# A change to a kernel

A Trainium2 kernel in Tile. Each change is traced through the code before it is run; then its result is given, and at the end why.

## The inputs

From the reference program:

~~~python
D_MODEL = 1024
BATCH = 1
SEQ = 512
DEPTH = 1
GRID_W = 64
HEAD_DIM = 64
A_HEADS = D_MODEL // (2 * HEAD_DIM)
A_KV_HEADS = A_HEADS // 4
A_WINDOW = 128
A_BLOCK = 128
B_HEADS = D_MODEL // (2 * HEAD_DIM)
B_KH_MAX = 8
B_KW = 16
D_FF = 4 * D_MODEL
EPS = 1e-6
A_WIDTH = A_HEADS * HEAD_DIM
A_KV_WIDTH = A_KV_HEADS * HEAD_DIM
B_WIDTH = B_HEADS * HEAD_DIM
IN_WIDTH = A_WIDTH + 2 * A_KV_WIDTH + 3 * B_WIDTH + 2 * D_MODEL
DEPTH_2 = 2
N_HEADS = D_MODEL // 128
QK_NOPE_DIM = 64
QK_ROPE_DIM = 32
QK_HEAD_DIM = QK_NOPE_DIM + QK_ROPE_DIM
V_HEAD_DIM = 64
ATTN_WIDTH = N_HEADS * V_HEAD_DIM
Q_LORA_RANK = D_MODEL // 4
KV_LORA_RANK = D_MODEL // 4
ROPE_THETA = 10000.0
Q_BLOCK = 128
FOURIER_WIDTH = D_MODEL // 2
FOURIER_GROUP_DIM = 128
N_FOURIER_GROUPS = FOURIER_WIDTH // FOURIER_GROUP_DIM
N_BRANCHES = 2
NORM_EPS = 1e-6
IN_WIDTH_2 = (Q_LORA_RANK + KV_LORA_RANK + QK_ROPE_DIM + ATTN_WIDTH
            + 2 * FOURIER_WIDTH + N_BRANCHES * D_MODEL)
def setup_inputs(seed=0):
    out = dict(first_inputs(seed))
    for name, value in second_inputs(seed + 1).items():
        if name != "x":
            out[name + "_2"] = value
    return out
def setup_inputs(seed=0):
    import zlib
    import numpy as np
    out = dict(_drawn_inputs(seed))
    spreads = {}
    factors = {'norm_mix': 8.0,
     'b_gate': 8.0,
     'sink': 8.0,
     'rpb': 6.852,
     'norm_mlp': 3.139,
     'norm_final': 2.822,
     'norm_g_2': 4.31,
     'q_latent_g_2': 8.0,
     'kv_latent_g_2': 8.0,
     'w_uq_2': 3.374,
     'q_head_g_2': 8.0,
     'k_head_g_2': 8.0,
     'b_merge_2': 8.0}
    for name, (base, spread) in spreads.items():
        noise = np.random.default_rng([zlib.crc32(name.encode()), seed]).standard_normal(out[name].shape)
        drawn = base * np.exp(spread * noise) if base else spread * noise
        out[name] = __import__('jax').numpy.asarray(drawn.astype(out[name].dtype))
    for name, factor in factors.items():
        out[name] = (out[name] * factor).astype(out[name].dtype)
    return out
~~~

## The kernel

This version passes the check below. Parts that the changes do not touch are left out, as marked.

~~~python
from collections import deque
import numpy as np
import concourse.bass as bass
import concourse.tile as tile
from concourse import mybir
F32 = mybir.dt.float32
F32R = mybir.dt.float32r
I32 = mybir.dt.int32
AF = mybir.ActivationFunctionType
ALU = mybir.AluOpType
AX = mybir.AxisListType
S, D = 512, 1024
EPS = 1e-6
NEG = -1e30
NSLOT = 20
def _r(a, n):
    return np.arange(a, a + n)
def plan():
    u = []
    def add(key, name, layer, rows, cols):
        u.append((key, name, layer, rows, cols))
    def win1(key, cols):
        add(key, "w_in", 0, _r(0, 1024), cols)
    def heads_a(base, p):
        return np.concatenate([_r(base + 64 * p, 64), _r(base + 64 * (p + 4), 64)])
    win1("kA", _r(512, 128))
    win1("vA", _r(640, 128))
    for p in range(4):
        win1(f"qA{p}", heads_a(0, p))
# ... lines 30 to 37 stand in the diff
        add(f"pA{jj}", "w_proj_a", 0, rows_a, _r(256 * jj, 256))
    for jj in range(4):
        win1(f"gB{2 * jj}", _r(3328 + 256 * jj, 128))
        add(f"pB{jj}", "w_proj_b", 0, _r(0, 512), _r(256 * jj, 256))
        win1(f"gB{2 * jj + 1}", _r(3328 + 256 * jj + 128, 128))
    for j in range(8):
        add(f"wo{j}", "w_out", 0, _r(0, 1024), _r(128 * j, 128))
    for h in range(2):
        for f in range(16):
            add(f"up{h}_{f}", "w_up", 0, _r(0, 1024), _r(2048 * h + 128 * f, 128))
        for j in range(8):
            for e in range(2):
                add(f"dn{h}_{j}_{e}", "w_down", 0, _r(2048 * h + 1024 * e, 1024), _r(128 * j, 128))
    for l in range(2):
        L = f"L{l}"
        def win2(key, c0, n=128, r0=0, nr=1024):
            add(L + key, "w_in_2", l, _r(r0, nr), _r(c0, n))
# ... lines 55 to 61 left out
        kn = np.concatenate([_r(128 * h, 64) for h in range(8)])
        add(L + "kn", "w_ukv_2", l, _r(0, 256), kn)
        add(L + "q0", "w_uq_2", l, _r(0, 256), _r(0, 384))
        add(L + "vv", "w_ukv_2", l, _r(0, 256), kn + 64)
        add(L + "q1", "w_uq_2", l, _r(0, 256), _r(384, 384))
# ... lines 67 to 72 left out
        for g0, nm, w in ((2080, "a", "w_attn_proj_2"), (3104, "f", "w_fourier_proj_2")):
# ... lines 74 to 80 left out
def unit_cols(u):
    key, name, layer, rows, cols = u
# ... lines 83 to 97 left out
class Kern:
# ... lines 99 to 105 left out
        self.raw, self.hl = {}, {}
        self.n_dma = self.n_split = 0
        self.cur = -1
    def act(self, out, in_, func=AF.Copy, scale=1.0, bias=None, accum=None):
        kw = {}
        if bias is not None:
            kw["bias"] = bias
        if accum is not None:
            kw["accum_out"] = accum
        self.nc.scalar.activation(out=out, in_=in_, func=func, scale=scale, **kw)
    def tt(self, out, a, b, op, eng=None):
        (eng or self.nc.vector).tensor_tensor(out=out, in0=a, in1=b, op=op)
    def ts(self, out, a, s1, op0, s2=None, op1=None, eng=None):
        kw = {} if op1 is None else {"op1": op1}
        (eng or self.nc.vector).tensor_scalar(out=out, in0=a, scalar1=s1, scalar2=s2, op0=op0, **kw)
    def stt(self, out, a, s, b, op0, op1):
        self.nc.vector.scalar_tensor_tensor(out=out, in0=a, scalar=s, in1=b, op0=op0, op1=op1)
    def mm3(self, ps, w, x, start, stop, **kw):
        (wh, wl), (xh, xl) = w, x
        mm = self.nc.tensor.matmul
        mm(ps, lhsT=wh, rhs=xh, start=start, stop=False, **kw)
        mm(ps, lhsT=wh, rhs=xl, start=False, stop=False, **kw)
        mm(ps, lhsT=wl, rhs=xh, start=False, stop=stop, **kw)
    def split(self, hi, lo, src, scale=None, eng=None):
        if scale is None:
            self.act(hi, src)
            self.tt(lo, src, hi.bitcast(F32), ALU.subtract, eng)
        else:
            self.act(hi, src, scale=scale)
            self.stt(lo, src, scale, hi.bitcast(F32), ALU.mult, ALU.subtract)
    def attach(self, gen, main_ns, n_steps):
        self.finish_side()
        self.side, self.credit = gen, 0.0
        self.spacing = main_ns / max(n_steps, 1)
# ... lines 140 to 154 left out
            t = self.wraw.tile([128, 1024], F32, name="wraw", tag="wraw")
# ... lines 156 to 159 left out
    def emit_split(self, upto):
        while self.n_split < min(upto, len(self.units)):
# ... lines 162 to 165 left out
            raw = self.raw.pop(i)
# ... lines 167 to 181 left out
    def slot(self, base=False):
        s = next(x for x in self.free if not base or any(x is r for r in self.R))
        self.free = deque(x for x in self.free if x is not s)
        return s
    def give(self, *slots):
        self.free.extend(slots)
    def tmp(self):
        return self.tmps.tile([128, 512], F32, name="tmp", tag="tmp")
    def ps(self, tag):
        return self.psum[tag].tile([128, 512], F32, name="ps_" + tag, tag=tag)
    def gcol(self, name, i=0, n=1):
        c = GC[name][0] + i
        return self.gv[:, c:c + n]
# ... lines 195 to 204 left out
    def transposes(self, ps, srcs, m=128):
        for i, s in enumerate(srcs):
            self.nc.tensor.transpose(ps[0:m, 128 * i:128 * i + 128], s, self.ident)
# ... lines 208 to 212 left out
    def rsqrt(self, out, v, n):
        y, a = self.nw[:, 0, 0:n], self.nw[:, 1, 0:n]
        self.ts(y.bitcast(I32), v.bitcast(I32), -0.5, ALU.mult, 1597463007.0, ALU.add)
        for i in range(3):
            self.tt(a, y, y, ALU.mult)
            self.stt(a, a, -0.5, v, ALU.mult, ALU.mult)
            self.stt(out if i == 2 else y, a, 1.5, y, ALU.add, ALU.mult)
    def bcast(self, dst, r4):
        ps = self.ps("t")
        for t in range(4):
            self.nc.tensor.matmul(
                ps[:, 128 * t:128 * t + 128], lhsT=r4[:, t:t + 1].to_broadcast([128, 128]),
                rhs=self.ident, start=True, stop=True, skip_group_check=True)
        self.act(dst, ps)
    def small(self, name, n):
        return self.sm.tile([128, n], F32, name=name)
    def run(self):
        tc, nc = self.tc, self.nc
        from contextlib import ExitStack
        with ExitStack() as st:
            def pool(name, bufs, **kw):
                return st.enter_context(tc.tile_pool(name=name, bufs=bufs, **kw))
            cst = pool("cst", 1)
            self.sm = pool("sm", 1)
            self.raw_bufs = 2
            self.wraw = pool("wraw", self.raw_bufs)
# ... lines 239 to 241 left out
            self.psum = {
                "mm": pool("ps_mm", 3, space=P), "s": pool("ps_s", 2, space=P),
                "t": pool("ps_t", 2, space=P), "pv": pool("ps_pv", 1, space=P),
# ... lines 245 to 247 left out
            self.ident = cst.tile([128, 128], F32, name="ident")
            self.gv = cst.tile([128, NG], F32, name="gv")
            self.rope = cst.tile([128, 2, 4, 32], F32, name="rope")
            self.ones = cst.tile([128, 2], F32, name="ones")
            self.nw = cst.tile([128, 2, 32], F32, name="nw")
            self.cd = cst.tile([128, 2, 256], F32R, name="cd")
# ... lines 254 to 260 stand in the diff
            nc.vector.memset(self.ones, 1.0)
            with tc.tile_pool(name="p0", bufs=1) as p0:
                self.start(p0)
            with tc.tile_pool(name="p1", bufs=1) as p1:
                self.block1(p1)
            with tc.tile_pool(name="pm", bufs=1) as pm:
                extra = [pm.tile([128, 2, 512], F32R, name=f"M{i}") for i in range(6)]
                self.give(*extra)
                self.mlp()
                self.free = deque(x for x in self.free if all(x is not e for e in extra))
            with tc.tile_pool(name="p2", bufs=1) as p2:
                self.alloc2(p2)
                for l in range(2):
                    self.layer(l)
    def start(self, p0):
# ... lines 276 to 283 stand in the diff
            if t == 1:
                nc.sync.dma_start(out=self.gv, in_=self.d["gv"])
                self.emit_dma(1)
        self.emit_dma(2)
        self.xg = [self.slot() for _ in range(8)]
# ... lines 289 to 323 stand in the diff
                    x = self.xg[kk]
                    self.mm3(self.first[k][:, cols], (wt[:, 0, c:c + 128], wt[:, 1, c:c + 128]),
                             (x[:, 0, cols], x[:, 1, cols]), kk == 0, kk == 7, skip_group_check=True)
        self.cur = 2
        nc.sync.dma_start(out=self.rope, in_=self.d["rope"])
        for j in range(4, 8):
            nc.sync.dma_start(out=self.xsp[j], in_=self.A[j])
        self.ts(self.bgh, self.gv[:, GC["bg"][0]:GC["bg"][0] + 48], 0.5, ALU.mult)
    def block1(self, p1):
        nc = self.nc
        xg = self.xg
        self.PT = [p1.tile([128, 2, 1536], F32R, name=f"PT{i}") for i in range(2)]
        self.SP = [p1.tile([128, 1280], F32, name=f"SP{i}") for i in range(2)]
# ... lines 337 to 344 stand in the diff
            wt = self.w(key)
# ... lines 346 to 378 stand in the diff
            self.act(v[:, :, :, 0:64], src)
            self.tt(v[:, :, :, 64:128], src, v[:, :, :, 0:64].bitcast(F32), ALU.subtract)
            return s
# ... lines 382 to 388 stand in the diff
        def run_a():
            for p in range(4):
                yield from self.pair1(0, p, qA[p], kA, vA)
            self.give(kA, vA)
            for p in range(4):
                qB, kB, vB = kvB[p]
# ... lines 395 to 408 stand in the diff
        for jj in range(4):
            wt = self.w(f"pA{jj}")
            for e in range(2):
                ps = self.ps("mm")
                self.mtile2(ps, wt, e, qA)
                a = self.MA[2 * jj + e]
                self.stt(a, a, 1.0, ps, ALU.add, ALU.mult)
            self.w_after()
        self.give(*qA)
        yB = [q for q, _, _ in kvB]
# ... lines 419 to 425 stand in the diff
        self.give(*m)
    def load_bias(self, n):
        if n < 16:
            self.nc.sync.dma_start(out=self.BI[n % 2], in_=self.d["bias"][n])
# ... lines 430 to 439 stand in the diff
            g = self.n_head + h
            if i == 0:
# ... lines 442 to 452 stand in the diff
            nc.vector.tensor_tensor_reduce(
                out=o, in0=ps[:, 0:w], in1=bi[:, boff[i]:boff[i] + w], scale=1.0,
                scalar=sink if br == 0 else -3e38, op0=ALU.add, op1=ALU.max,
                accum_out=st[:, i:i + 1])
            self.ts(st[:, 4 + i:5 + i], st[:, i:i + 1], -1.0, ALU.mult)
            self.act(o, o, AF.Exp, bias=st[:, 4 + i:5 + i], accum=st[:, 8 + i:9 + i])
            l = st[:, 8 + i:9 + i]
            if br == 0:
                self.act(st[:, 12 + i:13 + i], st[:, 4 + i:5 + i], AF.Exp, bias=sink)
                self.tt(st[:, 16 + i:17 + i], l, st[:, 12 + i:13 + i], ALU.add)
                l = st[:, 16 + i:17 + i]
            nc.vector.reciprocal(out=st[:, 20 + i:21 + i], in_=l)
            self.ts(o, o, st[:, 20 + i:21 + i], ALU.mult)
        def T(n):
# ... lines 467 to 515 stand in the diff
        m = []
        for jj in range(4):
            pw = None
            for e in range(2):
                j = 2 * jj + e
                wt = self.w(f"{gk}{j}")
                ps = self.ps("mm")
                self.mtile(ps, wt, 0, xg, 8)
                th = self.tmp()
                if scaled:
                    self.tt(th, ps, self.rb, ALU.mult)
                    self.act(th, th, AF.Tanh, scale=0.5, bias=bias[:, b0 + j:b0 + j + 1])
                else:
                    self.act(th, ps, AF.Tanh, scale=0.5, bias=bias[:, b0 + j:b0 + j + 1])
                if e == 0:
                    self.w_after()
                    pw = self.w(f"{pk}{jj}")
                if callable(y):
                    y = y()
                ps = self.ps("mm")
                self.mtile2(ps, pw, e, y)
                if final:
                    t2 = self.tmp()
                    self.stt(t2, th, 1.0, ps, ALU.add, ALU.mult)
                    self.tt(t2, t2, self.MA[j], ALU.add, nc.gpsimd)
                    s = self.slot()
                    self.split(s[:, 0, :], s[:, 1, :], t2, eng=nc.gpsimd)
                    m.append(s)
                else:
                    self.stt(self.MA[j], th, 1.0, ps, ALU.add, ALU.mult)
                self.w_after()
        return m
# ... lines 548 to 566 left out
    def w_out(self, L, scale, m, gain, last, resident):
# ... lines 568 to 570 left out
        xg = []
        for j in range(8):
            wt = self.w(f"{L}wo{j}")
# ... lines 574 to 582 left out
        self.xg = xg
    def finals(self, j):
        nc = self.nc
        ps = self.ps("t")
# ... lines 587 to 595 left out
    def mlp(self):
        nc = self.nc
        xg = self.xg
        r2 = self.small("r2", 4)
        for h in range(2):
            us = []
            for f in range(16):
                wt = self.w(f"up{h}_{f}")
                ps = self.ps("mm")
                self.mtile(ps, wt, 0, xg, 8)
                if h == 0 and f == 0:
                    pss = self.ps("s")
# ... lines 608 to 627 left out
            for j in range(8):
                ps = self.ps("mm")
                for e in range(2):
                    wt = self.w(f"dn{h}_{j}_{e}")
# ... lines 632 to 646 left out
        self.xg = nxt
    def alloc2(self, p2):
# ... lines 649 to 658 left out
        raw = self.tmps.tile([128, 512], F32, name="tmp", tag="tmp")
# ... lines 660 to 666 left out
    def layer(self, l):
# ... lines 668 to 672 left out
        L = f"L{l}"
        xg = self.xg
        G1, G2 = ("mm", "mm", "mm", "pv"), ("s", "s", "t", "t")
        r1, a1 = self.small(f"r1_{l + 1}", 4), self.small(f"a1_{l}", 4)
# ... lines 677 to 688 left out
        def natural(keys, nks, ncol, xs, tags):
            pss = [self.ps(t) for t in tags]
            k0, tot = 0, sum(nks)
            for key, nk in zip(keys, nks):
                wt = self.w(L + key)
                for k in range(nk):
                    c = k * ncol
                    for t in range(4):
                        x = xs[k0 + k]
                        ts_ = slice(128 * t, 128 * t + 128)
# ... lines 699 to 714 left out
        pss = self.ps("mm")
# ... lines 716 to 744 left out
        def uf(i):
            wt = self.w(L + f"uf{i}")
# ... lines 747 to 757 left out
        for src, g in ((qnf, f"kl_{l}"), (knf, f"ql_{l}")):
# ... lines 759 to 775 left out
        def nat2(key, ncol, cs, tags):
            wt = self.w(L + key)
            pss = [self.ps(t) for t in tags]
            for t in range(4):
                ts_ = slice(128 * t, 128 * t + 128)
# ... lines 781 to 786 left out
        for t in range(4):
            src = pk[t].rearrange("p (h d) -> p h d", h=8)
# ... lines 789 to 791 left out
            nc.vector.tensor_reduce(out=v4(hk)[:, :, t], in_=sq.rearrange("p (h d) -> p h d", h=8),
                                    axis=AX.X, op=ALU.add)
        self.w_after()
        def q_half(e, tags):
            pq = nat2(f"q{e}", 384, cqT, tags)
            for t in range(4):
# ... lines 798 to 800 left out
                nc.vector.tensor_reduce(
                    out=v4(hq)[:, 4 * e:4 * e + 4, t], in_=sq[:, 0:384].rearrange("p (h d) -> p h d", h=4),
                    axis=AX.X, op=ALU.add)
# ... lines 804 to 827 left out
        pv = nat2("vv", 512, ckvT, G1)
        V, vslots = [], []
        for t in range(4):
            s = self.slot()
            v = s.rearrange("p a b -> p (a b)").rearrange("p (h d) -> p h d", h=8)
            src = pv[t].rearrange("p (h d) -> p h d", h=8)
# ... lines 834 to 842 left out
        self.ts(hq, hq, 96.0 ** -0.5, ALU.mult)
        self.give(*cT)
        save_x(4, 8)
        zA, zF = self.A[4:8], self.A[0:4]
        def silu(key, dst):
            wt = self.w(L + key)
            ps = self.ps("mm")
            self.mtile(ps, wt, 0, xg, 8)
            t, th = self.tmp(), self.tmp()
            self.tt(t, ps, self.rb, ALU.mult)
            self.act(th, t, AF.Tanh, scale=0.5)
            self.stt(dst, th, 1.0, t, ALU.add, ALU.mult)
            self.w_after()
        self.oz = []
        self.attach(self.heads2(l, V, v4(hq), zA, prep), 11 * 5200, 8 * 4 * 2 + 8 * 4 + 6)
        for i in range(4):
            silu(f"za{i}", zA[i])
# ... lines 860 to 862 left out
        for i in range(4):
            silu(f"zf{i}", zF[i])
        bias = self.bgh[:, 16 + 16 * l:32 + 16 * l]
        fz = []
        phase = []
        def o_z():
            self.finish_side()
            self.give(*vslots)
# ... lines 871 to 878 stand in the diff
        def f_z():
            self.finish_side()
            phase[0].__exit__(None, None, None)
            return fz
        m = self.gates(L + "gf", L + "pf", f_z, xg, bias, 8, True, True)
        self.give(*fz)
# ... lines 885 to 948 stand in the diff
        def qk(h, which):
            src = self.qn if which == "q" else self.kn
            ps = self.ps("t")
            self.transposes(ps, [src[:, t, h, :] for t in range(4)], 96)
            s = self.slot()
            self.split(s[0:96, 0, :], s[0:96, 1, :], ps[0:96, :], self.gcol(f"{which}h_{l}")[0:96, :])
            sl[which, h] = s
        def Smm(n):
# ... lines 957 to 960 left out
            c = slice(128 * i, 128 * i + 128)
            self.mm3(ps, (q[0:96, 0, c], q[0:96, 1, c]), (k[0:96, 0, :], k[0:96, 1, :]), True, True)
            P = self.P[n % 4]
            r = rq[:, h, i:i + 1]
            nc.vector.tensor_reduce(out=st[:, i, 0:1], in_=ps, axis=AX.X, op=ALU.max, negate=True)
            self.tt(st[:, i, 1:2], st[:, i, 0:1], r, ALU.mult)
            self.act(P, ps, AF.Exp, scale=r, bias=st[:, i, 1:2], accum=st[:, i, 2:3])
            nc.vector.reciprocal(out=st[:, i, 3:4], in_=st[:, i, 2:3])
            self.ts(P, P, st[:, i, 3:4], ALU.mult)
            if i == 3:
                self.give(sl.pop(("q", h)), sl.pop(("k", h)))
        PTs = {}
        def T(n):
            h, i = divmod(n, 4)
            if i % 2 == 0:
                PTs[n // 2] = (self.slot(), self.slot())
            pt = PTs[n // 2]
            ps = self.ps("t")
            P = self.P[n % 4]
            self.transposes(ps, [P[:, 128 * j:128 * j + 128] for j in range(4)])
            src = ps.rearrange("p (j q) -> p j q", j=4)
            d = [x.rearrange("p a b -> p (a b)").rearrange("p (j q) -> p j q", j=4)
                 [:, :, 128 * (i % 2):128 * (i % 2) + 128] for x in pt]
            self.split(d[0], d[1], src)
        pvs = {}
        o32 = {}
        def PV(n2):
            h, half = divmod(n2, 2)
            if half == 0:
                pvs[h] = self.ps("pv")
            ps = pvs[h]
            pt = PTs.pop(n2)
            for j in range(4):
                for e in range(2):
                    x = pt[e].rearrange("p a b -> p (a b)")
                    nc.tensor.matmul(
                        ps[:, 256 * half:256 * half + 256], lhsT=V[j][:, h, :],
                        rhs=x[:, 256 * j:256 * j + 256], start=(j == 0 and e == 0),
                        stop=(j == 3 and e == 1), skip_group_check=True)
            self.give(*pt)
            if half == 0:
                return
            s = h % 2
            if s == 0:
                o32[h // 2] = self.o32[(h // 2) % 2]
            o = o32[h // 2]
            a, b = slice(64 * s, 64 * s + 64), slice(64 - 64 * s, 128 - 64 * s)
            t = self.tmp()
            self.act(t[a, :], ps[b, :])
            self.tt(o[a, :], ps[a, :], t[a, :], ALU.add)
        self.o32 = self.sq
# ... lines 1012 to 1020 stand in the diff
        qk(0, "k")
        yield
        for n in range(32 + 4):
            if n < 32:
                h, i = divmod(n, 4)
# ... lines 1026 to 1028 left out
                yield
                if i == 1 and h < 7:
                    qk(h + 1, "q")
                    yield
                if i == 2 and h < 7:
                    qk(h + 1, "k")
                    yield
            if 2 <= n < 34:
                T(n - 2)
                yield
            if n >= 4 and n % 2 == 0:
                n2 = (n - 4) // 2
                PV(n2)
                yield
                if n2 % 4 == 3:
                    fin(n2 // 4)
# ... lines 1045 to 1057 stand in the diff
    half = 16
    inv = np.float32(10000.0) ** (-np.arange(half, dtype=np.float32) / np.float32(half))
    ang = (pos.astype(np.float32)[:, None] * inv[None, :]).astype(np.float32).astype(np.float64)
    cos, sin = np.cos(ang), np.sin(ang)
    ct = np.concatenate([cos, cos], axis=1)
    sn = np.concatenate([-sin, sin], axis=1)
    rope = np.stack([ct, sn], axis=0).reshape(2, 4, 128, 32).transpose(2, 0, 1, 3)
    out["rope"] = np.ascontiguousarray(rope.astype(np.float32))
    out["ident"] = np.eye(128, dtype=np.float32)
# ... lines 1067 to 1082 stand in the diff
        dr = rk[None, :] - rq[:, None] + 7
        dc = np.clip(ck[None, :] - cq[:, None] + 15, 0, 30)
        for h in range(8):
            b[8 + h, :, off:off + w] = np.where(ok, rpb[h][dr, dc], np.float32(NEG))
    out = b[[0, 4, 1, 5, 2, 6, 3, 7] + list(range(8, 16))]
    return np.ascontiguousarray(out)
def _gains(I):
    g = np.ones((128, NG), np.float32)
# ... lines 1091 to 1093 left out
    cols = lambda a: np.asarray(a).reshape(-1, 128).T
    put("g1", cols(I["norm_mix"][0]))
    put("gm", cols(I["norm_mlp"][0]))
    put("gf", cols(I["norm_final"]))
    put("bg", cols(I["b_gate"][0]))
    put("sink", np.broadcast_to(I["sink"][0], (128, 8)))
    for l in range(2):
        put(f"g2_{l}", cols(I["norm_g_2"][l]))
        put(f"ql_{l}", cols(I["q_latent_g_2"][l]))
        put(f"kl_{l}", cols(I["kv_latent_g_2"][l]))
        put(f"bm_{l}", cols(I["b_merge_2"][l].reshape(-1)))
        for nm, src in (("q", I["q_head_g_2"][l]), ("k", I["k_head_g_2"][l])):
            g[0:64, GC[f"{nm}h_{l}"][0]] = src[0:64]
            r = np.asarray(src)[64:96]
            put(f"{nm}r_{l}", np.broadcast_to(np.concatenate([r, r[16:32], r[0:16]]), (128, 64)))
    return g
def arrays(I):
    t = _tables()
    us = plan()
    wall = np.zeros((len(us), 128, 1024), np.float32)
    for i, u in enumerate(us):
        key, name, layer, rows, cols = u
        w = I[name][layer][rows][:, cols]
        nk, nc_ = len(rows) // 128, len(cols)
        wall[i, :, 0:nk * nc_] = w.reshape(nk, 128, nc_).transpose(1, 0, 2).reshape(128, nk * nc_)
# ... lines 1119 to 1125 stand in the diff
def kernel(**inputs):
    import concourse.bacc as bacc
    from concourse.bass_utils import run_bass_kernel_spmd
    arr = arrays({k: np.asarray(v) for k, v in inputs.items()})
    nc = bacc.Bacc("TRN2", target_bir_lowering=False, num_devices=1)
    ins = {k: nc.dram_tensor(f"in_{k}", a.shape, mybir.dt.from_np(a.dtype), kind="ExternalInput").ap()
           for k, a in arr.items()}
    out = nc.dram_tensor("out", [S, D], F32, kind="ExternalOutput").ap()
# ... lines 1134 to 1136 left out
    return r.results[0]["out"].reshape(1, S, D)
~~~

## The check

Each version is built for the chip and then run in the instruction-level simulator with its race detector on. The run must end, and the outputs must be finite and agree with the reference within bounds. A version can fail by a data race, a semaphore race, a deadlock, NaN or inf, wrong values, a read of memory that it has not written, or a refusal by the build. The simulator fills memory that was never written with NaN and refuses most reads of bytes that still belong to an earlier tile. Tile gives a tile its slot at its first write; tiles of one tag take their slots in the order in which the code first writes them, while other ready work may be reordered; a deadlock over slots is found when the kernel is built. The race detector takes semaphore waits and drains, with what follows from them, as order. Queue order serves between TensorE's matmuls and transposes, except in the row-tile case below; on another engine it does not order a compute instruction's write after an earlier compute instruction's read, whatever the distance. It also counts as data races, when nothing orders them, two engines on one PSUM bank and 32-partition quadrant, reads included; two matmuls from different row tiles of one tiling mode into one bank and quadrant; and two Pool instructions in which different Q7 cores both read or both write the same 16 partitions, the cores being counted from each operand's start partition. A wait on an engine's compute instruction covers its earlier compute instructions. Most reads of SBUF or PSUM bytes last written under another tensor's name are refused, padding included.

## Change 1, to the kernel above

~~~diff
--- before.py
+++ after.py
@@ -30,8 +30,8 @@
     for j in range(8):
         win1(f"gA{j}", _r(2304 + 128 * j, 128))
     for p in range(4):
+        win1(f"vB{p}", _r(1792 + 128 * p, 128))
         win1(f"kB{p}", _r(1280 + 128 * p, 128))
-        win1(f"vB{p}", _r(1792 + 128 * p, 128))
         win1(f"qB{p}", _r(768 + 128 * p, 128))
     rows_a = np.concatenate([heads_a(0, p) for p in range(4)])
     for jj in range(4):
@@ -254,7 +254,8 @@
             self.bgh = cst.tile([128, 48], F32, name="bgh")
             self.rb = cst.tile([128, 512], F32, name="rb")
             self.ssum = [cst.tile([128, 512], F32, name=f"ssum{i}") for i in range(2)]
-            self.A = [cst.tile([128, 512], F32, name=f"A{i}") for i in range(12)]
+            self.AA = cst.tile([128, 12, 512], F32, name="AA")
+            self.A = [self.AA[:, i, :] for i in range(12)]
             self.R = [cst.tile([128, 2, 512], F32R, name=f"R{i}") for i in range(NSLOT)]
             self.MA = self.A[4:12]
             self.free = deque(self.R)
@@ -276,8 +277,7 @@
         nc = self.nc
         xn = [p0.tile([128, 1024], F32, name=f"xn{t}") for t in range(4)]
         junk = p0.tile([128, 1024], F32, name="junk")
-        ssq, r1, mh = self.small("ssq0", 4), self.small("r1_0", 4), self.small("mh", 2)
-        nc.vector.memset(mh, -0.5)
+        ssq, r1 = self.small("ssq0", 4), self.small("r1_0", 4)
         nc.sync.dma_start(out=self.ident, in_=self.d["ident"])
         for t in range(4):
             nc.sync.dma_start(out=xn[t], in_=self.d["x"][128 * t:128 * t + 128, :])
@@ -289,35 +289,29 @@
         keys = ("kA", "vA", "qA0")
         self.first = {k: self.ps("mm") for k in keys}
         for hf in range(2):
-            c2, cols = slice(2 * hf, 2 * hf + 2), slice(256 * hf, 256 * hf + 256)
-            for t in (2 * hf, 2 * hf + 1):
-                self.act(junk, xn[t], AF.Square, accum=ssq[:, t:t + 1])
-            self.ts(r1[:, c2], ssq[:, c2], 1.0 / D, ALU.mult, EPS, ALU.add)
-            self.tt(r1[:, c2], r1[:, c2], mh, ALU.pow, nc.gpsimd)
+            cols = slice(256 * hf, 256 * hf + 256)
             pss = [self.ps(t) for t in ("s", "s", "t", "t")]
             for t in range(2):
                 for j in range(8):
                     c = 256 * (j % 2) + 128 * t
                     nc.tensor.transpose(pss[j // 2][:, c:c + 128], xn[2 * hf + t][:, 128 * j:128 * j + 128], self.ident)
-            pb = self.ps("pv")
-            for t in range(2):
-                nc.tensor.matmul(
-                    pb[:, 128 * t:128 * t + 128], lhsT=r1[:, 2 * hf + t:2 * hf + t + 1].to_broadcast([128, 128]),
-                    rhs=self.ident, start=True, stop=True, skip_group_check=True)
-            self.act(self.rb[:, cols], pb[:, 0:256])
             if hf == 0:
                 self.emit_split(1)
             for j in range(8):
                 ps = pss[j // 2][:, 256 * (j % 2):256 * (j % 2) + 256]
-                h = self.tmp()[:, 0:256]
                 s = self.xg[j]
-                self.stt(h, ps, self.gcol("g1", j), self.rb[:, cols], ALU.mult, ALU.mult)
-                self.split(s[:, 0, cols], s[:, 1, cols], h, eng=nc.gpsimd if j % 2 else None)
+                self.split(s[:, 0, cols], s[:, 1, cols], ps, self.gcol("g1", j))
                 if j % 2:
-                    for jj in (j - 1, j):
-                        self.act(self.A[jj][:, cols], pss[j // 2][:, 256 * (jj % 2):256 * (jj % 2) + 256])
+                    self.act(self.AA[:, j - 1:j + 1, cols], pss[j // 2].rearrange("p (j c) -> p j c", j=2))
             self.emit_split(3)
+            for t in (2 * hf, 2 * hf + 1):
+                self.act(junk, xn[t], AF.Square, accum=ssq[:, t:t + 1])
+            if hf == 1:
+                self.ts(r1, ssq, 1.0 / D, ALU.mult, EPS, ALU.add)
+                self.rsqrt(r1, r1, 4)
             for i, k in enumerate(keys):
+                if hf == 1 and i == 2:
+                    self.bcast(self.rb, r1)
                 wt = self.hl[i]
                 for kk in range(8):
                     c = 128 * kk
@@ -337,8 +331,8 @@
         self.BI = [p1.tile([128, 896], F32, name=f"BI{i}") for i in range(2)]
         self.st1 = [p1.tile([128, 24], F32, name=f"st1_{i}") for i in range(2)]
         self.n_head = 0
-        perm_src = lambda ps: ps.rearrange("p (r b c) -> p b r c", r=8, b=4)
-        perm_dst = lambda t: t.rearrange("p (b r c) -> p b r c", r=8, b=4)
+        by_col = lambda t: t.rearrange("p (r c) -> p c r", r=8)
+        flat_col = lambda t: t.rearrange("p (c r) -> p c r", r=8)
         def proj(key):
             if key in self.first:
                 return self.first.pop(key)
@@ -346,33 +340,33 @@
             ps = self.ps("mm")
             self.mtile(ps, wt, 0, xg, 8)
             return ps
+        def scaled(key, scale, perm):
+            ps = proj(key)
+            t = self.tmp()
+            if perm:
+                self.stt(flat_col(t), by_col(ps), scale, by_col(self.rb), ALU.mult, ALU.mult)
+            else:
+                self.stt(t, ps, scale, self.rb, ALU.mult, ALU.mult)
+            return t
         def qk(key, scale, perm):
-            ps = proj(key)
+            t = scaled(key, scale, perm)
             s = self.slot()
-            hi, lo, src = s[:, 0, :], s[:, 1, :], ps
-            if perm:
-                hi, lo, src = perm_dst(hi), perm_dst(lo), perm_src(ps)
-            self.act(hi, src, scale=scale)
-            if scale == 1.0:
-                self.tt(lo, src, hi.bitcast(F32), ALU.subtract)
-            elif perm:
-                t = self.tmp()
-                tv = perm_dst(t)
-                self.ts(tv, src, scale, ALU.mult)
-                self.tt(s[:, 1, :], t, s[:, 0, :].bitcast(F32), ALU.subtract, nc.gpsimd)
-            else:
-                self.stt(lo, src, scale, hi.bitcast(F32), ALU.mult, ALU.subtract)
+            self.split(s[:, 0, :], s[:, 1, :], t, eng=nc.gpsimd)
             self.w_after()
             return s
         def vstack(key, perm):
-            ps = proj(key)
-            t = self.tmp()
-            self.act(perm_dst(t) if perm else t, perm_src(ps) if perm else ps)
+            t = scaled(key, 1.0, perm)
             self.w_after()
             return t
-        def vstack2(t):
+        def vstack2(t, perm):
             pt = self.ps("t")
-            self.transposes(pt, [t[:, 128 * b:128 * b + 128] for b in range(4)])
+            if perm:
+                ends = self.tmp()[:, 0:128]
+                nc.vector.tensor_copy(out=ends[:, 0:64], in_=t[:, 448:512])
+                nc.vector.tensor_copy(out=ends[:, 64:128], in_=t[:, 0:64])
+                self.transposes(pt, [ends] + [t[:, c:c + 128] for c in (64, 192, 320)])
+            else:
+                self.transposes(pt, [t[:, 128 * b:128 * b + 128] for b in range(4)])
             s = self.slot()
             v = s.rearrange("p a b -> p (a b)").rearrange("p (j h d) -> p j h d", j=4, h=2)
             src = pt.rearrange("p (j h d) -> p j h d", j=4, h=2)
@@ -382,7 +376,7 @@
         kA = qk("kA", 1.0, False)
         vt = vstack("vA", False)
         qA = [qk("qA0", 0.125, False)]
-        vA = vstack2(vt)
+        vA = vstack2(vt, False)
         self.load_bias(0)
         qA += [qk(f"qA{p}", 0.125, False) for p in range(1, 4)]
         kvB = []
@@ -395,14 +389,16 @@
                 yield from self.pair1(1, p, qB, kB, vB)
                 self.give(kB, vB)
         def qkv_b(p):
+            vt = vstack(f"vB{p}", True)
             kB = qk(f"kB{p}", 1.0, True)
-            vt = vstack(f"vB{p}", True)
             qB = qk(f"qB{p}", 0.125, True)
-            kvB.append((qB, kB, vstack2(vt)))
+            kvB.append((qB, kB, vstack2(vt, True)))
         self.attach(run_a(), 25 * 5200, 8 * 18)
         for j in range(8):
             ps = proj(f"gA{j}")
-            self.act(self.MA[j], ps, AF.Tanh, scale=0.5, bias=self.bgh[:, j:j + 1])
+            t = self.tmp()
+            self.tt(t, ps, self.rb, ALU.mult)
+            self.act(self.MA[j], t, AF.Tanh, scale=0.5, bias=self.bgh[:, j:j + 1])
             self.w_after()
         for p in range(4):
             qkv_b(p)
@@ -419,7 +415,7 @@
         def y_b():
             self.finish_side()
             return yB
-        m = self.gates("gB", "pB", y_b, xg, self.bgh, 8, None, True)
+        m = self.gates("gB", "pB", y_b, xg, self.bgh, 8, True, True)
         self.give(*yB)
         self.give(*xg)
         self.w_out("", 0.5, m, "gm", False, 4)
@@ -430,10 +426,16 @@
     def pair1(self, br, p, q, k, v):
         nc = self.nc
         y32 = self.tmp()
-        order = []
-        widths = (256, 384, 384, 256)
-        boff = (0, 256, 256, 640)
-        soff = (0, 256, 640, 1024)
+        if br == 0:
+            keys, widths = (0, 0, 128, 256), (256, 384, 384, 256)
+            boff, soff = (0, 256, 256, 640), (0, 256, 640, 1024)
+        else:
+            keys, widths = (0, 64, 192, 320), (192, 256, 256, 192)
+            boff, soff = (0, 192, 448, 704), (64, 256, 512, 768)
+            if p == 0:
+                for sp in self.SP:
+                    nc.gpsimd.memset(sp[:, 0:64], 0.0)
+                    nc.gpsimd.memset(sp[:, 960:1024], 0.0)
         vv = v.rearrange("p a b -> p (a b)").rearrange("p (j h d) -> p j h d", j=4, h=2)
         def S(n):
             h, i = divmod(n, 4)
@@ -442,11 +444,11 @@
                 self.load_bias(g + 1)
             rs = slice(64 * h, 64 * h + 64)
             st, sp, bi = self.st1[g % 2], self.SP[g % 2], self.BI[g % 2]
-            j0, w = max(i - 1, 0), widths[i]
+            k0, w = keys[i], widths[i]
             ps = self.ps("s")
             self.mm3(ps[:, 0:w],
                      (q[rs, 0, 128 * i:128 * i + 128], q[rs, 1, 128 * i:128 * i + 128]),
-                     (k[rs, 0, 128 * j0:128 * j0 + w], k[rs, 1, 128 * j0:128 * j0 + w]),
+                     (k[rs, 0, k0:k0 + w], k[rs, 1, k0:k0 + w]),
                      True, True)
             o = sp[:, soff[i]:soff[i] + w]
             sink = self.gcol("sink", p + 4 * h) if br == 0 else None
@@ -467,49 +469,59 @@
             h, i = divmod(n, 4)
             g = self.n_head + h
             sp, pt = self.SP[g % 2], self.PT[g % 2]
-            j0, w = max(i - 1, 0), widths[i]
-            nb = w // 128
+            w = widths[i]
             ps = self.ps("t")
-            self.transposes(ps, [sp[:, soff[i] + 128 * b:soff[i] + 128 * b + 128] for b in range(nb)])
-            s0 = (i + 1) * 128 + j0 * 256
-            src = ps[:, 0:w].rearrange("p (j q) -> p j q", j=nb)
-            dst = [pt[:, e, s0:s0 + 256 * nb].rearrange("p (j q) -> p j q", j=nb)[:, :, 0:128]
-                   for e in range(2)]
+            if br == 0:
+                nb, j0 = w // 128, max(i - 1, 0)
+                cs = [128 * b for b in range(nb)]
+                s0 = (i + 1) * 128 + j0 * 256
+            else:
+                nb, c0 = 2, -64 if i == 0 else 0
+                cs = (c0, c0 + 128)
+                s0 = 256 * i + 128
+            self.transposes(ps, [sp[:, soff[i] + c:soff[i] + c + 128] for c in cs])
+            src, dst = ps[:, 0:128 * nb], [pt[:, e, s0:s0 + 128 * nb] for e in range(2)]
+            if br == 0:
+                src = src.rearrange("p (j q) -> p j q", j=nb)
+                dst = [pt[:, e, s0:s0 + 256 * nb].rearrange("p (j q) -> p j q", j=nb)[:, :, 0:128]
+                       for e in range(2)]
             self.split(dst[0], dst[1], src)
         def PV(h):
             g = self.n_head + h
             pt = self.PT[g % 2]
             ps = self.ps("pv")
-            first = True
-            for j in range(4):
-                i0, i1 = max(j - 1, 0), min(j + 1, 3)
+            if br == 0:
+                todo = []
+                for j in range(4):
+                    i0, i1 = max(j - 1, 0), min(j + 1, 3)
+                    todo.append((j, j * 384 + (i0 - j + 1) * 128, i0, i1 - i0 + 1))
+            else:
+                todo = [(0, 128, 0, 1)] + [(j, 256 * j, j - 1, 2) for j in (1, 2, 3)] + [(0, 1024, 3, 1)]
+            for n, (j, c, i0, ni) in enumerate(todo):
                 for e in range(2):
-                    c = j * 384 + (i0 - j + 1) * 128
-                    w = (i1 - i0 + 1) * 128
                     nc.tensor.matmul(
-                        ps[:, 128 * i0:128 * i0 + w], lhsT=vv[:, j, h, :], rhs=pt[:, e, c:c + w],
-                        start=first, stop=(j == 3 and e == 1), skip_group_check=True)
-                    first = False
+                        ps[:, 128 * i0:128 * (i0 + ni)], lhsT=vv[:, j, h, :], rhs=pt[:, e, c:c + 128 * ni],
+                        start=(n == 0 and e == 0), stop=(n == len(todo) - 1 and e == 1), skip_group_check=True)
             a, b = slice(64 * h, 64 * h + 64), slice(64 - 64 * h, 128 - 64 * h)
             t = self.tmp()
             self.act(t[a, :], ps[b, :])
             o, x0, x1 = y32[a, :], ps[a, :], t[a, :]
             if br == 1:
-                o = o.rearrange("p (r b c) -> p b r c", r=8, b=4)
-                x0 = x0.rearrange("p (b r c) -> p b r c", r=8, b=4)
-                x1 = x1.rearrange("p (b r c) -> p b r c", r=8, b=4)
+                o = o.rearrange("p (r c) -> p c r", r=8)
+                x0 = x0.rearrange("p (c r) -> p c r", r=8)
+                x1 = x1.rearrange("p (c r) -> p c r", r=8)
             self.tt(o, x0, x1, ALU.add)
-        for n in range(8 + 3):
+        for n in range(8 + 4):
             if n < 8:
                 S(n)
                 yield
-            if 2 <= n < 10:
-                T(n - 2)
+            if 3 <= n < 11:
+                T(n - 3)
                 yield
-            if n in (6, 10):
-                PV(n // 6 - 1 if n == 6 else 1)
+            if n in (7, 11):
+                PV(n // 11)
                 yield
-        self.split(q[:, 0, :], q[:, 1, :], y32, eng=nc.gpsimd)
+        self.split(q[:, 0, :], q[:, 1, :], y32, eng=None if br == 1 and p == 3 else nc.gpsimd)
         self.n_head += 2
     def gates(self, gk, pk, y, xg, bias, b0, scaled, final, last_scale=None):
         nc = self.nc
@@ -871,8 +883,9 @@
             pa.__exit__(None, None, None)
             phase.append(tc.tile_pool(name=f"pf{l}", bufs=1))
             pool = phase[0].__enter__()
-            F = [pool.tile([128, 2, 1024], F32R, name=f"F{i}") for i in range(2)]
-            self.attach(self.fourier(F, r1, zF, fz), 6.8 * 7800, 13)
+            F = pool.tile([128, 2, 4, 256], F32R, name="F")
+            Y = [pool.tile([128, 2, 4, 128], F32, name=f"Y{i}") for i in range(4)]
+            self.attach(self.fourier(F, Y, r1, zF, fz), 6.8 * 7800, 13)
             return self.oz
         self.gates(L + "ga", L + "pa", o_z, xg, bias, 0, True, None)
         self.give(*self.oz)
@@ -885,64 +898,77 @@
         self.give(*xg)
         self.w_out(L, 0.25, m, "g2_1", l == 1, 0)
         self.give(*m)
-    def fourier(self, F, r1, zF, fz):
+    def fourier(self, F, Y, r1, zF, fz):
         nc = self.nc
         uT = []
         for g in range(4):
             s = self.slot()
             self.split(s[:, 0, :], s[:, 1, :], self.A[8 + g], eng=nc.gpsimd)
             uT.append(s)
-        for c in range(2):
-            raw = self.wraw.tile([128, 1024], F32, name="wraw", tag="wraw")
-            nc.sync.dma_start(out=raw, in_=self.d["dft_s"][c])
-            self.split(F[c][:, 0, :], F[c][:, 1, :], raw)
+        raw = self.wraw.tile([128, 1024], F32, name="wraw", tag="wraw")
+        nc.sync.dma_start(out=raw, in_=self.d["dft_s"])
+        flat = F.rearrange("p e r c -> p e (r c)")
+        self.split(flat[:, 0, :], flat[:, 1, :], raw)
         yield
-        view = lambda x: x.rearrange("p (k c) -> p c k", c=2)
         for gp in range(2):
-            EO = {}
+            pss = {}
+            for t in (2, 3, 0, 1):
+                ps = pss[t] = self.ps("s" if t > 1 else "t")
+                for e in range(2):
+                    ts_ = slice(128 * t, 128 * t + 128)
+                    u = uT[2 * gp + e]
+                    self.mm3(ps[:, 256 * e:256 * e + 256], (u[:, 0, ts_], u[:, 1, ts_]),
+                             (self.cd[:, 0, :], self.cd[:, 1, :]), True, True, skip_group_check=True)
+                if t == 3:
+                    yield
+            d = {}
             for t in range(2):
-                pss = []
-                for tt_ in (t + 2, t):
-                    ps = self.ps("s")
-                    for e in range(2):
-                        ts_ = slice(128 * tt_, 128 * tt_ + 128)
-                        u = uT[2 * gp + e]
-                        self.mm3(ps[:, 256 * e:256 * e + 256], (u[:, 0, ts_], u[:, 1, ts_]),
-                                 (self.cd[:, 0, :], self.cd[:, 1, :]), True, True, skip_group_check=True)
-                    pss.append(ps)
-                hi_t, E, O = self.tmp(), self.tmp(), self.tmp()
-                self.act(hi_t, pss[0], scale=r1[:, t + 2:t + 3])
-                self.stt(E, pss[1], r1[:, t:t + 1], hi_t, ALU.mult, ALU.add)
-                self.stt(O, pss[1], r1[:, t:t + 1], hi_t, ALU.mult, ALU.subtract)
-                for c, x in ((0, E), (1, O)):
-                    s = self.slot()
-                    self.split(s[:, 0, :], s[:, 1, :], x, eng=nc.gpsimd)
-                    EO[c, t] = s
-                yield
-            self.give(*uT[2 * gp:2 * gp + 2])
-            for g in (2 * gp, 2 * gp + 1):
-                ps = self.ps("t")
-                for c in range(2):
-                    wt = F[c]
-                    first = True
-                    for t in range(2):
-                        x = EO[c, t]
-                        for ab in range(2):
-                            c0 = 256 * (g % 2) + 128 * ab
-                            w0 = 512 * t + 256 * ab
-                            self.mm3(ps[:, 256 * c:256 * c + 256], (x[:, 0, c0:c0 + 128], x[:, 1, c0:c0 + 128]),
-                                     (wt[:, 0, w0:w0 + 256], wt[:, 1, w0:w0 + 256]),
-                                     first, t == 1 and ab == 1, skip_group_check=True)
-                            first = False
-                    if c == 0:
-                        yield
-                f = self.tmp()
-                self.tt(view(f), ps.rearrange("p (c k) -> p c k", c=2), view(zF[g]), ALU.mult)
+                x, sm, df = self.tmp(), self.tmp(), self.tmp()
+                self.act(x, pss[t + 2], scale=r1[:, t + 2:t + 3])
+                self.stt(sm, pss[t], r1[:, t:t + 1], x, ALU.mult, ALU.add)
+                self.stt(df, pss[t], r1[:, t:t + 1], x, ALU.mult, ALU.subtract)
+                d[t] = [v.rearrange("p (g a c) -> p a g c", g=2, a=2) for v in (sm, df)]
+            g2 = slice(2 * gp, 2 * gp + 2)
+            for ab in range(2):
+                o = 1 - ab
+                x0, x1 = d[0][0][:, ab], d[1][0][:, ab]
+                self.tt(Y[0][:, ab, g2, :], x0, x1, ALU.add)
+                self.tt(Y[2][:, ab, g2, :], x0, x1, ALU.subtract)
+                x0, x1 = d[0][1][:, ab], d[1][1][:, o]
+                self.tt(Y[1][:, ab, g2, :], x0, x1, ALU.add if ab else ALU.subtract)
+                self.tt(Y[3][:, ab, g2, :], x0, x1, ALU.subtract if ab else ALU.add)
+            yield
+        self.give(*uT)
+        ys = []
+        for r in (0, 2, 1, 3):
+            pair = []
+            for ab in range(2):
                 s = self.slot()
-                self.split(s[:, 0, :], s[:, 1, :], f, eng=nc.gpsimd)
-                fz.append(s)
-                yield
-            self.give(*EO.values())
+                self.split(s[:, 0, :], s[:, 1, :], Y[r][:, ab].rearrange("p g c -> p (g c)"),
+                           eng=nc.gpsimd if ab else None)
+                pair.append(s)
+            ys.append((r, pair))
+        f32 = {}
+        for r, pair in ys:
+            ps = self.ps("s")
+            for ab in range(2):
+                c = slice(128 * ab, 128 * ab + 128)
+                y = pair[ab]
+                self.mm3(ps, (F[:, 0, r, c], F[:, 1, r, c]), (y[:, 0, :], y[:, 1, :]), ab == 0, ab == 1)
+            f32[r] = Y[r][:, 0].rearrange("p g c -> p (g c)")
+            self.act(f32[r], ps)
+            self.give(*pair)
+            yield
+        for g in range(4):
+            ps = self.ps("t")
+            self.transposes(ps, [f32[r][:, 128 * g:128 * g + 128] for r in range(4)])
+            f = self.tmp()
+            by_r = lambda x: x.rearrange("p (k r) -> p r k", r=4)
+            self.tt(by_r(f), ps.rearrange("p (r k) -> p r k", r=4), by_r(zF[g]), ALU.mult)
+            s = self.slot()
+            self.split(s[:, 0, :], s[:, 1, :], f, eng=nc.gpsimd)
+            fz.append(s)
+            yield
     def heads2(self, l, V, rq, zA, prep):
         nc = self.nc
         sl = {}
@@ -1012,9 +1038,10 @@
         z_wait = []
         def fin(p):
             o = o32.pop(p)
-            self.tt(o, o, zA[p], ALU.mult, nc.gpsimd)
+            eng = None if p == 3 else nc.gpsimd
+            self.tt(o, o, zA[p], ALU.mult, eng)
             s = self.slot()
-            self.split(s[:, 0, :], s[:, 1, :], o, eng=nc.gpsimd)
+            self.split(s[:, 0, :], s[:, 1, :], o, eng=eng)
             self.oz.append(s)
         qk(0, "q")
         yield
@@ -1045,13 +1072,9 @@
 def _tables():
     pos = np.arange(S, dtype=np.float64)
     k = np.arange(512)
-    ang = 2 * np.pi * np.outer(np.arange(256), k) / 512
+    ang = 2 * np.pi * np.outer(np.arange(128), k) / 512
     c, s = np.cos(ang) / np.sqrt(512.0), -np.sin(ang) / np.sqrt(512.0)
-    out = {}
-    for nm, par in (("dft_e", 0), ("dft_o", 1)):
-        cc, ss = c[:, par::2], s[:, par::2]
-        out[nm] = np.concatenate(
-            [x[128 * t:128 * t + 128] for t in range(2) for x in (cc, ss)], axis=1).astype(np.float32)
+    out = {"dft_s": np.concatenate([x[:, r::4] for r in range(4) for x in (c, s)], axis=1).astype(np.float32)}
     d = np.arange(128)
     a = 2 * np.pi * np.outer(d, d) / 128
     out["dft_d"] = (np.concatenate([np.cos(a), np.sin(a)], axis=1) / np.sqrt(128.0)).astype(np.float32)
@@ -1067,16 +1090,15 @@
     return out
 def _bias(rpb):
     n = np.arange(512)
-    grid_tok = n.reshape(8, 4, 16).transpose(1, 0, 2).reshape(-1)
+    grid_tok = n.reshape(8, 64).T.reshape(-1)
     b = np.empty((16, 128, 896), np.float32)
     slopes = 2.0 ** (-np.arange(1, 9, dtype=np.float64))
-    bands = ((0, 0, 0, 256), (1, 0, 256, 384), (3, 256, 640, 256))
-    for i, k0, off, w in bands:
-        q, k = n[128 * i:128 * i + 128], n[k0:k0 + w]
-        dist = np.abs(q[:, None] - k[None, :])
+    for i, k0, off, w in ((0, 0, 0, 256), (1, 0, 256, 384), (3, 256, 640, 256)):
+        dist = np.abs(n[128 * i:128 * i + 128, None] - n[None, k0:k0 + w])
         for h in range(8):
             b[h, :, off:off + w] = np.where(dist <= 128, -slopes[h] * dist, NEG)
-        tq, tk = grid_tok[q], grid_tok[k]
+    for i, k0, off, w in ((0, 0, 0, 192), (1, 64, 192, 256), (2, 192, 448, 256), (3, 320, 704, 192)):
+        tq, tk = grid_tok[128 * i:128 * i + 128], grid_tok[k0:k0 + w]
         rq, cq, rk, ck = tq // 64, tq % 64, tk // 64, tk % 64
         start = np.clip(cq - 8, 0, 48)
         ok = (ck[None, :] >= start[:, None]) & (ck[None, :] < start[:, None] + 16)
@@ -1119,7 +1141,7 @@
     return {
         "x": np.ascontiguousarray(I["x"][0]), "wall": wall, "gv": _gains(I), "bias": _bias(I["rpb"][0]),
         "ident": t["ident"], "rope": t["rope"], "dft_d": t["dft_d"],
-        "dft_s": np.stack([t["dft_e"], t["dft_o"]]),
+        "dft_s": t["dft_s"],
     }
 def body(tc, ins, outs):
     Kern(tc, ins, outs["out"]).run()
~~~

### Trace

1. The hunks in the diff's order.
   - `plan`: the `vB` unit moves ahead of `kB`.
   - `A` becomes 12 views of one tile `AA`, with the same bytes.
   - `start`: `mh`, the Pool `pow` and the use of PSUM `pv` go. `xg` now holds x·g1 without the row norm. `rsqrt` and `bcast` fill `rb` once.
   - `block1`: projections are multiplied by `rb`. Branch B becomes column-major. `vstack2` gains `ends`. `gA` and `gB` are scaled.
   - `pair1`: new key windows, zero pads in `SP`, new `PT` offsets, and T and PV one trip later.
   - `fourier`: a radix-4 form with one `F`, four `Y`, and PSUM tags s and t.
   - `fin`: the last product moves to VectorE.
   - Host tables and bias are rebuilt to match.

2. Weight order. The plan now gives vB, kB, qB, and `qkv_b` calls `vstack(vB)`, `qk(kB)`, `qk(qB)`. The two agree.

3. `start`. `self.split(s[:, 0, cols], s[:, 1, cols], ps, self.gcol("g1", j))` reads PSUM on ScalarE and then on VectorE. Each instruction has one PSUM input, and Tile orders these same-bank pairs. The copy `self.AA[:, j - 1:j + 1, cols]` is [128,2,256] and its source is [128,2,256], with j=0 in columns 0:256 as the transposes put it. `AA` therefore still holds raw x. The four `ssq` columns are written in trips hf=0 (0,1) and hf=1 (2,3), before `self.ts(r1, ssq, ...)`.

4. Does `rsqrt(r1, r1, 4)` destroy its own operand? `out` is written only at i == 2 by `self.stt(out if i == 2 else y, a, 1.5, y, ...)`, after the last read of `v` in the line before. It is safe. `nw[:, 0]` and `nw[:, 1]` are written before being read. `bcast` puts r1 for token 128t+n at column 128t+n on every partition, and takes a third `t` tile once the splits and the copy into `AA` free one. It is emitted before `block1`, so `rb` is defined when `scaled` reads it.

5. Is every consumer of the unnormalised `xg` scaled? kA, vA, qA, kB, vB and qB go through `scaled`, `gA` has `self.tt(t, ps, self.rb, ALU.mult)`, and `gB` passes `True` for `scaled` in `gates`. `pA` and `pB` read y, not xg. All are covered. The second `start=True` on a `first` bank (hf=1) clears bits only; columns 0:256 are finished and keep their data, as the Trainium skill's PSUM page states.

6. Column-major layout. `by_col(ps)` and `flat_col(t)` are both [128,64,8], and token r·64+c goes to c·8+r. The host's `n.reshape(8, 64).T` gives the same order. GpSimd in `qk` touches only `t` and the slot, all SBUF.

7. Do the key windows cover the mask? start = clip(c−8,0,48), 16 columns wide.
   - i=0: columns 0..22, tokens below 184, window 0..192.
   - i=1: columns 8..38, tokens 64..311, window 64..320.
   - i=2: columns 24..54, tokens 192..439, window 192..448.
   - i=3: columns 40..63, window 320..512.
   
   Bias offsets 0, 192, 448, 704 plus 192 end at 896, the width of `BI`. Branch A still fills 0..896.

8. `SP` and the pads. Scores land at 64..256, 256..512, 512..768 and 768..960. The pads 0:64 and 960:1024 are zeroed at p == 0 on both tiles, after branch A's accesses in program order, and no later branch B write reaches them. T at i=0 reads 0..128 (pad, keys 0..63) and 128..256 (keys 64..191). At i=3 it reads 768..896 (keys 320..447) and 896..1024 (keys 448..511, pad). The value tile `ends` is keys 448..511 then 0..63, so tile 0 fits both uses, and the zeros cancel the other half.

9. `PT`. s0 = 256i+128 gives blocks 128, 256 / 384, 512 / 640, 768 / 896, 1024. PV reads tile 0 at 128 for i=0, tile 1 at 256..512 for i=0,1, tile 2 at 512 for i=1,2, tile 3 at 768 for i=2,3, and tile 0 at 1024 for i=3. All 1152 columns were written, below 1536. Only the first matmul has `start`, so later ones add on 0:128 and overwrite fresh columns. For branch A the `todo` list reproduces the old offsets.

10. Trips of `pair1`: S at 0..7, T at 3..10, PV at 7 (`7 // 11` = 0) and 11 (1). T(0..3) ends at n=6 before PV(0); T(7) is at n=10 before PV(1). The yields number 18, as attached. With two `SP` and two `PT`, T(4) at n=7 writes the other `PT`.

11. Fourier algebra. Stage one gives U=x·cos and V=x·sin, Z=U−iV. For k=4q+r the four token blocks combine with (−i)^{tr}. r=0 and r=2 are sum and difference of the two `sm`. r=1 needs U0−V1 and V0+U1 of the `df`; the code gives subtract at ab=0 and add at ab=1 with `o = 1 - ab`. r=3 has the signs reversed, as coded. The table is c and s at `r::4`, 4·2·128 = 1024 columns, matching `F` and `raw`. Output row q of residue r becomes token 4q+r through `by_r`. The values agree.

12. `f32[r]` reuses `Y[r][:, 0]`, whose readers are the hi and lo splits, both emitted earlier and tracked by Tile. The transposes read F32 against F32 `ident`. Yields: 1+4+4+4 = 13, as attached.

13. Slot list. xg 8 + oz 4 + uT 4 = 16. After `self.give(*uT)` it is 12, then 8 pair slots make 20 = NSLOT, enough. The old peak was also 8 on the side (uT 4, EO 4). Then fz refills as pairs are freed. It closes.

14. PSUM in `fourier`: t=2,3 take both `s` banks and t=0,1 both `t` banks; across the yield the main stream in `gates` uses `mm`. No cycle appears.

15. Tag `tmp`. In `fourier`, in the order written, `sm` and `df` for both t stay live until the `Y` adds, together with `x` of t=1, and `gates` may hold `th`: six at once in that order, where the old form had about four. Too few buffers could be a deadlock at build time. The `tmps` pool's count is in lines left out, so this stays open.

16. Space: `F` 8 KiB and `Y` 16 KiB against 16 KiB before, opened after `pa` is closed. The total cannot be formed from the printed lines. `wraw` is taken once where it was taken twice.

17. `fin` at p == 3 and the last `y32` split move to VectorE, with SBUF operands starting at partition 0. Nothing there crosses quadrants.

18. Forecast. No printed line gives a fault. The riskiest new access is T's read of the pad columns, closed by `nc.gpsimd.memset(sp[:, 960:1024], 0.0)` and its partner. The remaining doubt is the unseen `tmps` depth in step 15, and after it the space of `pf`. A pass is the likelier result.

Verdict before the run: it passes the check (chance of passing: 77 in 100).

### Result

The version passed the check.

## Why change 1 passed

A near version failed with a data race:

~~~text
PsumBankConflict: PSUM bank conflict (core 0): PE WRITE(ps_pv_1806) and the earlier PE WRITE(ps_pv_1806) both use PSUM bank 7, partitions 0-31, and nothing orders them: the earlier instruction is PE instruction #900 and engine PE is only synchronized with PE instructions through #881. PSUM collision: two Tensor Engine matmuls from different row tiles (stationary operands at SBUF partitions 0 and 64, tiling mode 64x128) write the same PSUM bank quadrant (partitions 0-127 and 0-127) without ordering. The PE array runs different row tiles of one tiling mode concurrently; on trn2 this is NRT error 1004 (PSUM_COLLISION) at 4 or more fp32 columns per matmul and silently wrong sums at 1-2 columns.
[cut]
~~~

From that version to this one:

~~~diff
--- before.py
+++ after.py
@@ -363,6 +363,6 @@
             if perm:
                 ends = self.tmp()[:, 0:128]
-                nc.vector.tensor_copy(out=ends.rearrange("p (a b) -> p a b", b=64),
-                                      in_=t.rearrange("p (a b) -> p a b", b=64)[:, 0:8:7, :])
+                nc.vector.tensor_copy(out=ends[:, 0:64], in_=t[:, 448:512])
+                nc.vector.tensor_copy(out=ends[:, 64:128], in_=t[:, 0:64])
                 self.transposes(pt, [ends] + [t[:, c:c + 128] for c in (64, 192, 320)])
             else:
@@ -432,5 +432,9 @@
         else:
             keys, widths = (0, 64, 192, 320), (192, 256, 256, 192)
-            boff = soff = (0, 192, 448, 704)
+            boff, soff = (0, 192, 448, 704), (64, 256, 512, 768)
+            if p == 0:
+                for sp in self.SP:
+                    nc.gpsimd.memset(sp[:, 0:64], 0.0)
+                    nc.gpsimd.memset(sp[:, 960:1024], 0.0)
         vv = v.rearrange("p a b -> p (a b)").rearrange("p (j h d) -> p j h d", j=4, h=2)
         def S(n):
@@ -473,5 +477,6 @@
                 s0 = (i + 1) * 128 + j0 * 256
             else:
-                nb, cs = 2, (0, w - 128)
+                nb, c0 = 2, -64 if i == 0 else 0
+                cs = (c0, c0 + 128)
                 s0 = 256 * i + 128
             self.transposes(ps, [sp[:, soff[i] + c:soff[i] + c + 128] for c in cs])
@@ -486,18 +491,15 @@
             pt = self.PT[g % 2]
             ps = self.ps("pv")
-            full = slice(0, 128)
             if br == 0:
                 todo = []
                 for j in range(4):
                     i0, i1 = max(j - 1, 0), min(j + 1, 3)
-                    todo.append((full, j, j * 384 + (i0 - j + 1) * 128, i0, i1 - i0 + 1))
+                    todo.append((j, j * 384 + (i0 - j + 1) * 128, i0, i1 - i0 + 1))
             else:
-                todo = [(slice(0, 64), 0, 128, 0, 1)]
-                todo += [(full, j, 256 * j, j - 1, 2) for j in (1, 2, 3)]
-                todo += [(slice(64, 128), 0, 1024, 3, 1)]
-            for n, (rows, j, c, i0, ni) in enumerate(todo):
+                todo = [(0, 128, 0, 1)] + [(j, 256 * j, j - 1, 2) for j in (1, 2, 3)] + [(0, 1024, 3, 1)]
+            for n, (j, c, i0, ni) in enumerate(todo):
                 for e in range(2):
                     nc.tensor.matmul(
-                        ps[:, 128 * i0:128 * (i0 + ni)], lhsT=vv[rows, j, h, :], rhs=pt[rows, e, c:c + 128 * ni],
+                        ps[:, 128 * i0:128 * (i0 + ni)], lhsT=vv[:, j, h, :], rhs=pt[:, e, c:c + 128 * ni],
                         start=(n == 0 and e == 0), stop=(n == len(todo) - 1 and e == 1), skip_group_check=True)
             a, b = slice(64 * h, 64 * h + 64), slice(64 - 64 * h, 128 - 64 * h)
~~~

Branch B is the fragile place: key tile 0 holds two 64-key halves, one for query block 0 and one for block 3. The near version multiplied only the useful half, with `vv[rows, j, h, :]` and rows 0:64 or 64:128. The matmuls from both row tiles wrote one `ps_pv` bank. The message refuses exactly that: stationary operands at partitions 0 and 64, mode 64x128, bank 7, the earlier write being PE instruction #900 and PE synchronized only through #881. Likely #900 is a rows 0:64 matmul opening the list and its partner a rows 64:128 one closing it; the later id is not printed.

The rule comes from the message and the PSUM page of the Trainium skill: different row tiles of one tiling mode may not write one bank and quadrant at once, and software must order them.

Now `lhsT=vv[:, j, h, :], rhs=pt[:, e, c:c + 128 * ni]` spans all 128 rows. The unused half must therefore contribute zero: the two memsets zero `SP` 0:64 and 960:1024, `c0 = -64` pulls the left pad into block 0's transpose, and `ends` now holds keys 448..511, then 0..63, to match.

Row tiles remain in `S`, where `rs` starts at 0 or 64. There each score tile gets its own `ps("s")`; one of two banks is reused only after its VectorE reader, which waited for the earlier matmuls.

On a chip. No chip run of this version is shown, and a pass in the simulator leaves that open.

The trace in hindsight. The forecast was right. Step 8 decided it: pads, transposes and `ends` agree, "the zeros cancel the other half". Step 9 settled the offsets, but neither step asked which PE row tiles write the `pv` bank, the hazard that the near run shows; the `S` row tiles were not examined either.

Step 9 is false in "All 1152 columns were written": branch B writes 128..1151, which is 1024 columns; 0..127 are neither written nor read there.

Step 15 rested on the unprinted `tmps` depth and step 16 on an unprinted space total. The pass settles both for this build: no slot deadlock and no refusal for space. The slot count of step 13 also held.

To carry over. When a contraction is cut to part of the partitions, check whether matmuls at different start partitions accumulate into one PSUM bank and quadrant with only queue order between them; a full-height matmul over zeroed rows avoids it, provided those rows are really written.
